# A change to a kernel

A Trainium2 kernel in Tile. Each change is traced through the code before it is run; then its result is given, and at the end why.

## The inputs

From the reference program:

~~~python
D_MODEL = 1024
BATCH = 1
SEQ = 512
DEPTH = 1
A_HEADS = 8
A_GROUPS = 2
A_HPG = A_HEADS // A_GROUPS
HEAD_DIM = 64
A_WIDTH = A_HEADS * HEAD_DIM
KV_WIDTH = A_GROUPS * HEAD_DIM
CMP_BLOCK = 32
CMP_STRIDE = 16
CMP_HIDDEN = 128
SLC_BLOCK = 64
SLC_TOP_N = 16
WINDOW = 512
Q_BLOCK = 128
ROPE_THETA = 10000.0
FORCE_SCORE = 1e30
B_HEADS = 4
B_KDIM = 128
B_VDIM = 128
B_FWIDTH = B_HEADS * B_KDIM
B_WIDTH = B_HEADS * B_VDIM
CHUNK = 64
NORM_EPS = 1e-5
IN_SPLITS = (A_WIDTH,
             6 * KV_WIDTH,
             A_HEADS * 3,
             A_WIDTH,
             B_FWIDTH,
             B_FWIDTH,
             B_WIDTH,
             B_WIDTH,
             D_MODEL,
             D_MODEL)
IN_WIDTH = sum(IN_SPLITS)
SPLIT_POINTS = tuple(int(v) for v in np.cumsum(IN_SPLITS)[:-1])
kernel_name = "nsa_hgrn2_gated_parallel_deepnorm"
_drawn_inputs = setup_inputs
def setup_inputs(seed: int = 0) -> dict:
    key = jax.random.key(seed)
    ks = jax.random.split(key, 20)
    beta = (8 * DEPTH) ** -0.25
    nrm = lambda k, shape, s: jax.random.normal(k, shape, jnp.float32) * s
    return {
        "x": nrm(ks[0], (BATCH, SEQ, D_MODEL), 1.0),
        "w_in": nrm(ks[1], (DEPTH, D_MODEL, IN_WIDTH), D_MODEL ** -0.5),
        "b_in": nrm(ks[2], (DEPTH, IN_WIDTH), 0.01),
        "pe_cmp_k": nrm(ks[3], (DEPTH, CMP_BLOCK, HEAD_DIM), 0.1),
        "w_cmp_k1": nrm(ks[4], (DEPTH, CMP_BLOCK * HEAD_DIM, CMP_HIDDEN), (CMP_BLOCK * HEAD_DIM) ** -0.5),
        "w_cmp_k2": nrm(ks[5], (DEPTH, CMP_HIDDEN, HEAD_DIM), CMP_HIDDEN ** -0.5),
        "pe_cmp_v": nrm(ks[6], (DEPTH, CMP_BLOCK, HEAD_DIM), 0.1),
        "w_cmp_v1": nrm(ks[7], (DEPTH, CMP_BLOCK * HEAD_DIM, CMP_HIDDEN), (CMP_BLOCK * HEAD_DIM) ** -0.5),
        "w_cmp_v2": nrm(ks[8], (DEPTH, CMP_HIDDEN, HEAD_DIM), CMP_HIDDEN ** -0.5),
        "hgrn_lb_logits": nrm(ks[9], (DEPTH + 1, B_FWIDTH), 0.1),
        "hgrn_norm_g": 1.0 + nrm(ks[10], (DEPTH, B_WIDTH), 0.01),
        "w_branch_a": nrm(ks[11], (DEPTH, A_WIDTH, D_MODEL), beta * A_WIDTH ** -0.5),
        "w_branch_b": nrm(ks[12], (DEPTH, B_WIDTH, D_MODEL), beta * B_WIDTH ** -0.5),
        "w_out": nrm(ks[13], (DEPTH, D_MODEL, D_MODEL), beta * D_MODEL ** -0.5),
        "ln_g": 1.0 + nrm(ks[14], (DEPTH, D_MODEL), 0.01),
        "ln_b": nrm(ks[15], (DEPTH, D_MODEL), 0.01),
    }
def setup_inputs(seed=0):
    import zlib
    import numpy as np
    out = dict(_drawn_inputs(seed))
    spreads = {}
    factors = {'b_in': 8.0,
     'pe_cmp_k': 8.0,
     'w_cmp_k1': 8.0,
     'w_cmp_k2': 8.0,
     'pe_cmp_v': 8.0,
     'w_cmp_v1': 5.123,
     'w_cmp_v2': 4.009,
     'hgrn_lb_logits': 8.0,
     'hgrn_norm_g': 8.0,
     'w_branch_a': 2.974,
     'ln_g': 5.75,
     'ln_b': 5.727}
    for name, (base, spread) in spreads.items():
        noise = np.random.default_rng([zlib.crc32(name.encode()), seed]).standard_normal(out[name].shape)
        drawn = base * np.exp(spread * noise) if base else spread * noise
        out[name] = __import__('jax').numpy.asarray(drawn.astype(out[name].dtype))
    for name, factor in factors.items():
        out[name] = (out[name] * factor).astype(out[name].dtype)
    return out
~~~

## The kernel

This version passes the check below. Parts that the changes do not touch are left out, as marked.

~~~python
from contextlib import ExitStack
import numpy as np
import concourse.bass as bass
import concourse.tile as tile
from concourse import mybir
from concourse._compat import with_exitstack
F32 = mybir.dt.float32
F32R = mybir.dt.float32r
I32 = mybir.dt.int32
AF = mybir.ActivationFunctionType
ALU = mybir.AluOpType
AX = mybir.AxisListType
S = 512
DM = 1024
P = 128
KT = DM // P
# ... lines 17 to 23 stand in the diff
    0, 512, 1280, 1304, 1816, 2328, 2840, 3352, 3864, 4888)
C_END = 5912
_COLS = {"kcmp": C_KV, "vcmp": C_KV + 128, "kslc": C_KV + 256, "v0": C_KV + 384,
         "kwin": C_KV + 512, "v1": C_KV + 640}
# ... lines 28 to 34 stand in the diff
NB = 4 + len(M_TILES)
NV, PV = 256 + 24, 320
BRANCH = [("b", 0), ("b", 2), ("b", 4), ("a", 0), ("a", 2), ("b", 6), ("a", 4), ("a", 6)]
def _columns(name):
# ... lines 39 to 42 left out
O_LB = NB
O_NG = O_LB + 8
O_PEK = O_NG + 4
O_PEV = O_PEK + 16
# ... lines 47 to 57 stand in the diff
        for run in list(self.runs):
            if run[1] <= self.now:
                wait = next(run[0], None)
                if wait is None:
                    self.runs.remove(run)
                else:
                    run[1] = self.now + wait
        for work in self.late:
# ... lines 66 to 71 stand in the diff
@with_exitstack
def layer_kernel(ctx: ExitStack, tc: tile.TileContext, xT, xn, w0, wi, wf, wv, small, brow, consts,
                 w1, w2, wbr, wout, lng, lnb, out):
    nc = tc.nc
    V, A, G = nc.vector, nc.scalar, nc.gpsimd
    class T:
        @staticmethod
        def matmul(*a, **k):
            return tc.keep_in_program_order(nc.tensor.matmul(*a, **k))
        @staticmethod
        def transpose(*a, **k):
            return tc.keep_in_program_order(nc.tensor.transpose(*a, **k))
    def dma(o, i):
# ... lines 85 to 92 stand in the diff
    pst = ctx.enter_context(tc.tile_pool(name="pst", bufs=2, space=bass.MemoryType.PSUM))
    pso = ctx.enter_context(tc.tile_pool(name="pso", bufs=2, space=bass.MemoryType.PSUM))
    def T2(n=512, dt=F32):
# ... lines 96 to 101 stand in the diff
        return pa.tile([P, 512], F32, name="pa", tag="pa")
    def PS():
        return pss.tile([P, 512], F32, name="pss", tag="pss")
    def PT():
        return pst.tile([P, 512], F32, name="pst", tag="pst")
    def PO():
        return pso.tile([P, 512], F32, name="pso", tag="pso")
    def dma_act(o, i):
        tc.keep_in_program_order(A.dma_start(o, i))
    def act_set(name):
        return tc.keep_in_program_order(A.preload_act_table_set(name)).ins
    def split2(src, dst_hi, dst_lo):
        A.copy(dst_hi, src)
        V.tensor_tensor(dst_lo, src, dst_hi.bitcast(F32), ALU.subtract)
    first = T2(), T2()
    halves = slice(0, 256), slice(256, 512)
    for n in halves:
        dma(first[0][:, n], xT[:, 0, n])
        dma_act(first[1][:, n], w0[0][:, n])
# ... lines 121 to 123 left out
    warm = PO()
    for _ in range(7):
        T.matmul(warm[:, 0:128], zero, zero, start=True, stop=True)
    sml = cst.tile([P, O_END], F32, name="sml")
    con = cst.tile([P, K_SM], F32, name="con")
    xh, xl = [], []
    fps = [PO(), PO(), PS(), PS()]
    for kt in range(KT):
        xr, wr = first if kt == 0 else (T2(), T2())
        if kt:
            dma(xr, xT[:, kt])
            dma(wr, w0[kt])
        if kt == 4:
            dma(sml, small)
        h, l, wh, wl = T2(dt=F32R), T2(dt=F32R), T2(dt=F32R), T2(dt=F32R)
        xh.append(h)
        xl.append(l)
        if kt == 0:
            for n in halves:
                A.copy(h[:, n], xr[:, n])
                tc.keep_in_program_order(V.tensor_copy(wh[:, n], wr[:, n]))
                tc.keep_in_program_order(V.tensor_tensor(l[:, n], xr[:, n], h[:, n].bitcast(F32), ALU.subtract))
                tc.keep_in_program_order(V.tensor_tensor(wl[:, n], wr[:, n], wh[:, n].bitcast(F32), ALU.subtract))
            for i, j in ((0, 0), (1, 0), (0, 1), (1, 1)):
                for a, b in ((wh, h), (wh, l), (wl, h)):
                    for m in (2 * j, 2 * j + 1):
                        T.matmul(fps[m][:, halves[i]], a[:, 128 * m:128 * m + 128], b[:, halves[i]],
                                 start=i == 0 and a is wh and b is h, stop=False)
# ... lines 152 to 161 left out
    raws, parts = {}, {}
    def load(i):
        if i < len(order) and i not in raws:
            raws[i] = strm.tile([P, 1024], F32, name="wraw", tag="wraw")
            dma(raws[i], wf[i] if i < len(M_TILES) else wbr[i - len(M_TILES)])
    def split(i):
        if i < len(order) and i not in parts:
            hi = strm.tile([P, 1024], F32R, name="whi", tag="whi")
            lo = strm.tile([P, 1024], F32R, name="wlo", tag="wlo")
            split2(raws[i], hi, lo)
            parts[i] = hi, lo
    for i in range(3):
        load(i)
    smask, cosT, sinT, amask = [T2() for _ in range(4)]
    dma(con, consts[:, 0:K_SM])
    for i, t in enumerate((smask, cosT, sinT, amask)):
        dma(t, consts[:, K_SM + 512 * i:K_SM + 512 * i + 512])
    ident = con[:, K_ID:K_ID + 128]
# ... lines 180 to 184 left out
    ones = cst.tile([P, 32], F32, name="ones")
    G.memset(ones, 1.0 / 128.0)
    hbias = cst.tile([P, NB], F32, name="hbias")
    epst = cst.tile([P, 1], F32, name="epst")
    G.memset(epst, EPS)
    V.tensor_scalar(hbias, sml[:, 0:NB], 0.5, None, ALU.mult)
    attn_sb = [T2() for _ in range(4)]
    for t in attn_sb:
        G.memset(t, 0.0)
    kcB = cst.tile([P, 32], F32, name="kcB")
    vv = cst.tile([P, 4, 2, 256], F32R, name="vv")
    asum = cst.tile([P, 4, 512], F32, name="asum")
    vcB = cst.tile([P, 128], F32, name="vcB")
    split(0)
    sig_f = []
    for m in range(4):
        s = T2()
        A.activation(s, fps[m], AF.Sigmoid, bias=bias(m))
        sig_f.append(s)
    split(1)
    weave = _Weave()
    def proj(name):
        i = M_INDEX[name]
        load(i + 3)
        split(i + 2)
        hi, lo = parts[i]
        ps = PA()
        for kt in range(KT):
            if kt % 2 == 0:
                weave.tick()
            c = slice(128 * kt, 128 * kt + 128)
# ... lines 216 to 274 stand in the diff
        ps = PA()
        for kt in range(KT):
            if kt % 2 == 0:
                weave.tick()
            T.matmul(ps, xh[kt][:, c], wis[kt][0], start=kt == 0, stop=False)
            T.matmul(ps, xh[kt][:, c], wis[kt][1], start=False, stop=False)
            T.matmul(ps, xl[kt][:, c], wis[kt][0], start=False, stop=kt == KT - 1)
        v = T2()
        tc.keep_in_program_order(V.tensor_tensor(v, ps, bri, ALU.add))
        vi.append(v)
    vtail = []
    def split_vtail():
        for k in range(2):
            raw, hi, lo = T2(NV), T2(NV, F32R), T2(NV, F32R)
            dma(raw, wv[k])
            split2(raw, hi, lo)
            vtail.append((hi, lo))
    def proj_v():
        i = M_INDEX["v0"]
        load(i + 3)
        split(i + 2)
        load(i + 4)
        for tt in range(4):
            c = slice(128 * tt, 128 * tt + 128)
            ps = PA()
            for kt in range(KT):
                if kt % 4 == 0:
                    weave.tick()
                if kt < 6:
                    n = slice(PV * (kt % 3), PV * (kt % 3) + NV)
                    hi, lo = (t[:, n] for t in parts[i + kt // 3])
                else:
                    hi, lo = vtail[kt - 6]
                T.matmul(ps[:, 0:NV], xh[kt][:, c], hi, start=kt == 0, stop=False)
                T.matmul(ps[:, 0:NV], xh[kt][:, c], lo, start=False, stop=False)
                T.matmul(ps[:, 0:NV], xl[kt][:, c], hi, start=False, stop=kt == KT - 1)
            v = T2(NV)
            tc.keep_in_program_order(V.tensor_tensor(v, ps[:, 0:NV], brv, ALU.add))
            vd = vv[:, tt].rearrange("p b (g c) -> p b g c", c=64)
            v4 = v[:, 0:256].rearrange("p (b g c) -> p b g c", b=2, c=64)
            split2(v4, vd[:, :, 0:4:3], vd[:, :, 1:3])
            G.tensor_copy(gat[:, tt], v[:, 256:NV])
            vts.append(vv[:, tt])
        gates()
        split(i + 3)
    def silu_tile(name):
        ps, m = proj(name)
        s, dst = T2(), T2()
        A.activation(s, ps, AF.Sigmoid, bias=bias(m))
# ... lines 324 to 326 left out
        ps, m = proj(name)
        r = T2()
        A.activation(r, ps, AF.Identity, bias=bias(m))
# ... lines 330 to 333 left out
        ps = PT()
# ... lines 335 to 354 left out
    def hgrn(h):
# ... lines 356 to 365 left out
        eb, e1, e2 = T2(), T2(), T2()
# ... lines 367 to 388 left out
        ps = transpose4(e2, 3)
# ... lines 390 to 394 left out
        at = attn_sb[h]
# ... lines 396 to 405 left out
        st = T2()
# ... lines 407 to 424 left out
    def hgrn_norm():
        while len(osq) < 4:
            yield 1
        yield D["n0"]
        pm = PS()
# ... lines 430 to 432 left out
        V.tensor_scalar(rs, pm, EPS, None, ALU.add)
        yield D["n1"]
# ... lines 435 to 438 left out
        exps.append(act_set("exp_and_others"))
        rms = []
        for h in range(4):
            rms.append(T2())
            for b in range(4):
                dma(rms[h][32 * b:32 * b + 32], rs[32 * h:32 * h + 32])
            yield 3
        yield D["n2"] - 9
        for h in range(4):
            while "zb%d" % h not in zs:
                yield 1
            o = osq[h][0]
            G.tensor_tensor(o, o, rms[h], ALU.mult)
# ... lines 452 to 454 left out
            split2(o, *ob[h])
            yield 1
    def cmp_hidden(a, de):
        tt = T2()
        for g in range(2):
            for r in range(2):
                dma(tt[64 * r:64 * r + 64, 256 * g:256 * g + 256],
# ... lines 462 to 464 left out
        for t in mvv:
            G.memset(t[:, :, :, 31], 0.0)
        yield D["c0"]
        pe = sml[:, (O_PEK, O_PEV)[a]:(O_PEK, O_PEV)[a] + 16]
        ttv = tt.rearrange("p (g n e) -> p g n e", g=2, e=8)
        for jh in range(2):
            V.tensor_tensor(mvv[jh][:, :, :, 0:31], ttv[:, :, jh:jh + 31].rearrange("p g n e -> p e g n"),
                            pe[:, 8 * jh:8 * jh + 8].unsqueeze(2).unsqueeze(3).to_broadcast([P, 8, 2, 31]),
                            ALU.add)
        mvs[a] = mv
    mvs, ready = [None, None], set()
    def cmp_kv():
# ... lines 477 to 482 stand in the diff
                T.matmul(hp[64 * a:64 * a + 64, 0:128], mvs[a][j // 8][:, 64 * (j % 8):64 * (j % 8) + 64],
                         w1s[a][j // 4][:, 128 * (j % 4):128 * (j % 4) + 128], start=j == 0, stop=j == 15)
            if j == 7:
                yield 1
        he, hs = T2(128), T2(128)
        A.activation(he, hp[:, 0:128], AF.Exp, scale=-1.0)
        V.tensor_scalar(he, he, 1.0, None, ALU.add)
# ... lines 490 to 495 stand in the diff
        V.tensor_copy(hT[:, 0:64], ps[:, 0:64])
# ... lines 497 to 502 stand in the diff
            T.matmul(ps[:, 64 + 64 * g:128 + 64 * g], hT[:, 64 + 128 * g:192 + 128 * g], w2s[:, 128:192],
                     start=False, stop=g == 1)
        for g in range(2):
            V.tensor_copy(kcB[64 * g:64 * g + 64], ps[64 * g:64 * g + 64, 32 * g:32 * g + 32])
        A.copy(vcB, ps[:, 64:192])
        ready.add("cmp")
    gat = cst.tile([P, 4, 24], F32, name="gat")
    gv = gat.rearrange("p i (h b) -> p i h b", b=3)
    def gates():
        gflat = gat.rearrange("p i c -> p (i c)")
        A.activation(gflat, gflat, AF.Exp, scale=-1.0)
        V.tensor_scalar(gflat, gflat, 1.0, 2.0, ALU.add, ALU.mult)
        V.reciprocal(gflat, gflat)
        V.tensor_tensor(gv[:, :, :, 0], gv[:, :, :, 0], rvalid.unsqueeze(2).to_broadcast([P, 4, 8]), ALU.mult)
        ready.add("gates")
    def rope(raw):
        rot, r = T2(), T2()
        for b in range(4):
            dma(rot[32 * b:32 * b + 32], raw[32 * (b ^ 1):32 * (b ^ 1) + 32])
        V.tensor_tensor(r, raw, cosT, ALU.mult)
        return r, rot
    KH = cst.tile([P, 2, 512], F32R, name="kh")
    KL = cst.tile([P, 2, 512], F32R, name="kl")
    def keys(br, raw):
        r, rot = rope(raw)
        yield D["r0"]
        V.tensor_tensor(rot, rot, sinT, ALU.mult)
        V.tensor_tensor(r, r, rot, ALU.add)
        split2(r, KH[:, br], KL[:, br])
        ready.add("keys%d" % br)
    QAB = {}
    def queries(m, q):
        r, rot = rope(q)
        yield D["r0"]
        V.tensor_tensor(rot, rot, sinT, ALU.mult)
        V.tensor_tensor(r, r, rot, ALU.add)
        QAB[m] = T2(dt=F32R), T2(dt=F32R)
# ... lines 540 to 547 stand in the diff
                gs = slice(64 * g, 64 * g + 64)
                T.matmul(pg[g][32 * m:32 * m + 32], kcB[gs], qraw[m][gs], start=True, stop=True)
        sT = T2(), T2()
        A.copy(sT[0], pg[0])
        V.tensor_copy(sT[1], pg[1])
        yield D["p2"]
# ... lines 554 to 559 stand in the diff
        V.tensor_tensor(s.rearrange("p (i m n) -> p i m n", i=4, n=32),
                        ps.rearrange("p (i m n) -> p i m n", i=4, n=32),
                        cmask.unsqueeze(2).to_broadcast([P, 4, 4, 32]), ALU.add)
        mx = SM(16, "mx")
        V.tensor_reduce(mx, s3, AX.X, ALU.max)
        V.tensor_tensor(s3, s3, mx.unsqueeze(2).to_broadcast([P, 16, 32]), ALU.subtract)
        A.activation(s, s, AF.Exp, scale=0.125)
        yield D["p0"]
        while "gates" not in ready:
            yield 1
        V.tensor_reduce(mx, s3, AX.X, ALU.add)
        V.reciprocal(mx, mx)
        mxm = mx.rearrange("p (i m) -> p i m", i=4)
# ... lines 573 to 649 stand in the diff
                rows = slice(32 * m, 32 * m + 32)
                T.matmul(pc[m][64 * g:64 * g + 64], vcB[rows, 64 * g:64 * g + 64], PTc[g][rows],
# ... lines 652 to 747 stand in the diff
                yield 1
            r = asum[:, m]
            V.tensor_tensor(r, r, zs["za%d" % m], ALU.mult)
            oa[m] = T2(dt=F32R), T2(dt=F32R)
            split2(r, *oa[m])
            yield 1
    oa = [None] * 4
    vi, vts, wis = [], [], []
    bri, brv = T2(), T2(NV)
    dma(bri, brow[:, 0:512].to_broadcast([P, 512]))
    dma(brv, brow[:, 512:512 + NV].to_broadcast([P, NV]))
    qs = []
    for m in range(4):
        his = T4()
        for kt in (2 * m, 2 * m + 1):
            raw, hi, lo = T2(), his[:, kt % 2], T2(dt=F32R)
            dma(raw, wi[kt])
            split2(raw, hi, lo)
# ... lines 766 to 772 stand in the diff
            dma(w1s[a][j], w1[a, :, 512 * j:512 * j + 512])
    nat = act_set("natural_log_exp_and_others")
    with tc.issue_after(nat):
        lower_bounds()
        for h in range(4):
            k, lf = T2(), T2()
            fg = sig_f[h]
            V.tensor_scalar(fg, fg, oml[:, h:h + 1], lb[:, h:h + 1], ALU.mult, ALU.add)
            V.tensor_scalar(k, fg, -1.0, 1.0, ALU.mult, ALU.add)
            A.activation(lf, fg, AF.Ln)
            klf[h] = k, lf
    exps.append(act_set("exp_and_others"))
    def cmp_tile(a, name):
        ps, m = proj(name)
# ... lines 787 to 789 left out
        weave.start(cmp_hidden(a, de))
    qraw = []
    def q_tile(m):
        qraw.append(evac("q%d" % m))
        weave.start(queries(m, qraw[m]))
    for t in range(4):
        weave.start(hgrn(t), D["h0"])
        proj_i(t)
    for name in SEQ:
        if name[1:] == "cmp":
            cmp_tile("kv".index(name[0]), name)
            if name[0] == "v":
                weave.start(cmp_kv())
            continue
        if name[0] == "k":
            weave.start(keys(int(name == "kwin"), evac(name)))
            continue
        if name[0] == "q":
            m = int(name[1])
            if m == 0:
                split_vtail()
            q_tile(m)
            if m == 1:
# ... lines 813 to 825 stand in the diff
            A.activation(t, ps, AF.Tanh, bias=hbias[:, m:m + 1], scale=0.5)
        V.scalar_tensor_tensor(z, t, 1.0, z, ALU.add, ALU.mult)
        zs[name] = z
    wo, woraw = [], {}
    def load_out(kt):
        if 0 <= kt < 8:
            woraw[kt] = [T2(), T2()]
            for hf in range(2):
                dma(woraw[kt][hf], wout[kt, :, 512 * hf:512 * hf + 512])
    def minus_mean(src, scale=1.0):
        s = SM(2, "rsum")
        for hf in range(2):
            A.activation(src[hf], src[hf], AF.Identity, scale=scale, accum_out=s[:, hf:hf + 1])
        nm = SM(1, "nm")
        V.tensor_scalar(nm, s[:, 0:1], s[:, 1:2], -1.0 / DM, ALU.add, ALU.mult)
        return nm
# ... lines 842 to 844 left out
    def split_out(kt):
        hl = [(T2(dt=F32R), T2(dt=F32R)) for _ in range(2)]
        nm = wmean[kt]
        for raw, (hi, lo) in zip(woraw[kt], hl):
            A.activation(hi, raw, AF.Identity, bias=nm)
            V.scalar_tensor_tensor(lo, raw, nm, hi.bitcast(F32), ALU.add, ALU.subtract)
        wo.append(hl)
# ... lines 852 to 855 left out
            split_out(n)
        if 0 <= n + 1 < 8:
            mean_out(n + 1)
    gm = {}
# ... lines 860 to 866 stand in the diff
            out_ahead(2 * i + "ab".index(c) - 16)
    y, rb = [], {}
    lg, lbn = [T2(), T2()], [T2(), T2()]
    for n, (mix, m0) in enumerate(BRANCH):
        i = len(M_TILES) + n
        load(i + 3)
        split(i + 2)
        hi, lo = parts[i]
        if mix == "a" and m0 == 0:
            weave.drain()
        for m in (m0, m0 + 1):
            ps = (PA, PS)[m % 2]()
            for kt in range(4):
                if kt % 2 == 0:
                    weave.tick()
                o4 = (oa if mix == "a" else ob)[kt]
                c = slice(512 * (m - m0) + 128 * kt, 512 * (m - m0) + 128 * kt + 128)
                T.matmul(ps, hi[:, c], o4[0], start=kt == 0, stop=False)
                T.matmul(ps, hi[:, c], o4[1], start=False, stop=False)
                T.matmul(ps, lo[:, c], o4[0], start=False, stop=kt == 3)
            r = T2()
            V.scalar_tensor_tensor(r, gm["g%s%d" % (mix, m)], 1.0, ps, ALU.add, ALU.mult)
            if mix == "b":
                rb[m] = r
            else:
                V.tensor_tensor(r, r, rb[m], ALU.add)
                hl = T2(dt=F32R), T2(dt=F32R)
                split2(r, *hl)
                y.append(hl)
        out_ahead(n)
    for hf in range(2):
        n = slice(512 * hf, 512 * hf + 512)
# ... lines 899 to 905 stand in the diff
        nm = minus_mean(res[tt], ALPHA)
        for hf in range(2):
            A.activation(res[tt][hf], res[tt][hf], AF.Identity, bias=nm)
    eye, r2h, r2l = T2(128, F32R), T2(256, F32R), T2(256, F32R)
    rlast = res[3][1][:, 256:512]
    V.tensor_copy(eye, ident)
    A.activation(r2h, rlast, AF.Identity, scale=2.0)
    V.scalar_tensor_tensor(r2l, rlast, 2.0, r2h.bitcast(F32), ALU.mult, ALU.subtract)
    def outputs(ps, tt, hf, a, b):
        c = slice(128 * tt, 128 * tt + 128)
        for kt in range(8):
            hi, lo = wo[kt][hf]
            T.matmul(ps, y[kt][0][:, c], hi[:, a:b], start=kt == 0, stop=False)
            T.matmul(ps, y[kt][0][:, c], lo[:, a:b], start=False, stop=False)
            T.matmul(ps, y[kt][1][:, c], hi[:, a:b], start=False, stop=kt == 7)
            yield kt
    for tt in range(3):
        bst = SM(12, "bst")
        xr = res[tt]
        bank = (PT, PO, PA)[tt]
        pso_ = bank(), bank()
        runs = [outputs(pso_[hf], tt, hf, 0, 512) for hf in range(2)]
        if tt == 0:
            for _ in zip(*runs):
                pass
        for hf in range(2):
            for _ in runs[hf]:
                pass
            V.scalar_tensor_tensor(xr[hf], pso_[hf], 0.5, xr[hf], ALU.mult, ALU.add)
            V.bn_stats(bst[:, 6 * hf:6 * hf + 6], xr[hf])
            V.tensor_tensor(xr[hf], xr[hf], lg[hf], ALU.mult)
        ag = SM(2, "ag")
        V.bn_aggr(ag, bst[:, 0:12])
        rs = SM(1, "rs")
        with tc.issue_after(nat):
            A.activation(rs, ag[:, 1:2], AF.Sqrt, bias=epst)
        V.reciprocal(rs, rs)
        for hf in range(2):
            V.scalar_tensor_tensor(xr[hf], xr[hf], rs[:, 0:1], lbn[hf], ALU.mult, ALU.add)
            dma(out[128 * tt:128 * tt + 128, 512 * hf:512 * hf + 512], xr[hf])
    xr, ss, junk = res[3], SM(4, "ss"), T2()
    for u, (hf, a, b) in enumerate(((0, 0, 512), (1, 0, 256))):
        ps = PS()[:, 0:b - a]
        for _ in outputs(ps, 3, hf, a, b):
            pass
        V.scalar_tensor_tensor(xr[hf][:, a:b], ps, 0.5, xr[hf][:, a:b], ALU.mult, ALU.add)
        A.activation(junk[:, 0:b - a], xr[hf][:, a:b], AF.Square, accum_out=ss[:, u:u + 1])
        V.tensor_tensor(xr[hf][:, a:b], xr[hf][:, a:b], lg[hf][:, a:b], ALU.mult)
    V.tensor_scalar(ss[:, 0:1], ss[:, 0:1], 1.0 / DM, EPS, ALU.mult, ALU.add)
    V.scalar_tensor_tensor(ss[:, 1:2], ss[:, 1:2], 1.0 / DM, ss[:, 0:1], ALU.mult, ALU.add)
    ps = PT()[:, 0:256]
    run = outputs(ps, 3, 1, 256, 512)
    next(run)
    T.matmul(ps, eye, r2h, start=False, stop=False)
    T.matmul(ps, eye, r2l, start=False, stop=False)
    for _ in run:
# ... lines 962 to 967 left out
    for hf, a, b, store in ((0, 0, 512, dma), (1, 0, 256, dma_act), (1, 256, 512, dma)):
# ... lines 969 to 988 left out
def kernel(**inputs):
    import concourse.bacc as _bacc
    from concourse.bass_utils import run_bass_kernel_spmd as _run
# ... lines 992 to 995 left out
    w0 = np.ascontiguousarray(w[:, C_F:C_F + 512].reshape(8, 128, 512))
    wi = np.ascontiguousarray(w[:, C_I:C_I + 512].reshape(8, 128, 512))
    wf = np.zeros((len(M_TILES), 128, 8, 128), f32)
# ... lines 999 to 1001 left out
    for m, name in enumerate(M_TILES):
        c = _columns(name)
        wf[m] = w[:, c].reshape(8, 128, 128).transpose(1, 0, 2)
# ... lines 1005 to 1007 left out
    for j in range(2):
        t = wf[M_INDEX["v%d" % j]].reshape(128, 1024)
# ... lines 1010 to 1018 left out
    w1 = np.stack([a[n][0].reshape(16, 128, 128).transpose(1, 0, 2).reshape(128, 2048)
                   for n in ("w_cmp_k1", "w_cmp_v1")])
    w2 = np.concatenate([a["w_cmp_k2"][0], a["w_cmp_k2"][0], a["w_cmp_v2"][0]], axis=1)
    wb = np.stack([a["w_branch_a"][0].reshape(2, 4, 64, 1024).transpose(1, 0, 2, 3).reshape(512, 1024),
                   a["w_branch_b"][0]]).reshape(2, 4, 128, 8, 128)
    wbr = np.stack([np.concatenate([wb["ab".index(c), :, :, m + j].transpose(1, 0, 2).reshape(128, 512)
                                    for j in range(2)], axis=1) for c, m in BRANCH])
    arrays_in = dict(
        xT=xT, xn=x, w0=w0, wi=wi,
# ... lines 1028 to 1034 stand in the diff
        arrays["in_%s_dram" % name] = v
        args.append(nc.dram_tensor("in_%s_dram" % name, v.shape, mybir.dt.from_np(v.dtype),
                                   kind="ExternalInput").ap())
    args.append(nc.dram_tensor("out_0_dram", (S, DM), F32, kind="ExternalOutput").ap())
    with tile.TileContext(nc) as tc:
# ... lines 1040 to 1042 left out
~~~

## The check

Each version is built for the chip and then run in the instruction-level simulator with its race detector on. The run must end, and the outputs must be finite and agree with the reference within bounds. A version can fail by a data race, a semaphore race, a deadlock, NaN or inf, wrong values, a read of memory that it has not written, or a refusal by the build. The simulator fills memory that was never written with NaN and refuses most reads of bytes that still belong to an earlier tile. Tile gives a tile its slot at its first write; tiles of one tag take their slots in the order in which the code first writes them, while other ready work may be reordered; a deadlock over slots is found when the kernel is built.

## Change 1, to the kernel above

~~~diff
--- before.py
+++ after.py
@@ -17,7 +17,6 @@
 NEG = -1.0e30
 ALPHA = 2.0 ** 0.25
 EPS = 1e-5
-ROWS, LAST = "ga1", "gb2"
 AHEAD = 1
 FIRST = 2.0 ** -64
 C_Q, C_KV, C_G, C_ZA, C_QB, C_F, C_I, C_ZB, C_GA, C_GB = (
@@ -28,7 +27,7 @@
 for _n, _c, _k in (("qb", C_QB, 4), ("q", C_Q, 4), ("zb", C_ZB, 4), ("za", C_ZA, 4),
                    ("ga", C_GA, 8), ("gb", C_GB, 8)):
     _COLS.update({"%s%d" % (_n, _i): _c + 128 * _i for _i in range(_k)})
-SEQ = "kcmp vcmp kslc kwin q0 q1 v zb0 q2 zb1 q3 zb2 zb3 za0 za1 za2 za3".split()
+SEQ = "kslc q0 kwin q1 v q2 q3 kcmp vcmp zb0 zb1 zb2 zb3 za0 za1 za2 za3".split()
 M_TILES = ("qb0 qb1 qb2 qb3 " + " ".join(SEQ).replace(" v ", " v0 v1 ") + " "
            "ga0 gb0 ga1 gb1 ga2 gb2 ga3 gb3 ga4 gb4 ga5 gb5 ga6 gb6 ga7 gb7").split()
 M_INDEX = {n: i for i, n in enumerate(M_TILES)}
@@ -47,11 +46,11 @@
 O_END = O_PEV + 16
 K_ID, K_TRI, K_CM, K_RV, K_SM, K_COS, K_SIN, K_MASK, K_END = (
     0, 128, 256, 384, 388, 900, 1412, 1924, 2436)
-D = dict(h0=8, h2=4, h3=6, h4=2, h5=8, h6=4, n0=3, n1=2, n2=9, c0=1, c1=6, c2=7, c3=7,
-         r0=5, p0=4, p1=9, p2=1, b0=2, a0=3, a1=0, a3=1, a4=1, a5=1, s0=15, s2=0, s3=1, a6=1, v0=2, v1=3, v2=2, v3=3, w0=2, w1=1, w2=2, w3=4, a7=2, a8=1)
+D = dict(h0=8, h2=4, h3=6, h4=2, h5=8, h6=4, n0=3, n1=2, n2=9, c0=1, c1=6, c2=7, c3=7, r0=5, p0=4, p1=9, p2=1,
+         s0=10, s2=0, s3=1, v0=10, v1=10, v2=9, v3=11, e0=4, e1=3, t0=2, t1=4, t2=3, t3=1, t4=2, a5=1)
 class _Weave:
     def __init__(self):
-        self.now, self.runs, self.late, self.edge = 0, [], [], 0
+        self.now, self.runs, self.late, self.held = 0, [], [], 0
     def start(self, chain, delay=0):
         self.runs.append([chain, self.now + delay])
     def tick(self):
@@ -66,6 +65,10 @@
             work()
         self.late.clear()
         self.now += 1
+    def claim(self, ticks):
+        while self.now < self.held:
+            yield 1
+        self.held = self.now + ticks
     def drain(self):
         while self.runs:
             self.tick()
@@ -85,8 +88,10 @@
         tc.keep_in_program_order(nc.sync.dma_start(o, i))
     cst = ctx.enter_context(tc.tile_pool(name="cst", bufs=1))
     strm = ctx.enter_context(tc.tile_pool(name="strm", bufs=3))
-    t2 = ctx.enter_context(tc.tile_pool(name="t2", bufs=63))
-    t4 = ctx.enter_context(tc.tile_pool(name="t4", bufs=4))
+    t2 = ctx.enter_context(tc.tile_pool(name="t2", bufs=57))
+    t4 = ctx.enter_context(tc.tile_pool(name="t4", bufs=3))
+    big = ctx.enter_context(tc.tile_pool(name="big", bufs=1))
+    turn = ctx.enter_context(tc.tile_pool(name="turn", bufs=1))
     sm = ctx.enter_context(tc.tile_pool(name="sm", bufs=8))
     pa = ctx.enter_context(tc.tile_pool(name="pa", bufs=2, space=bass.MemoryType.PSUM))
     pss = ctx.enter_context(tc.tile_pool(name="pss", bufs=2, space=bass.MemoryType.PSUM))
@@ -96,6 +101,8 @@
         return t2.tile([P, n], dt, name="t2", tag="t2")
     def T4():
         return t4.tile([P, 2, 512], F32R, name="t4", tag="t4")
+    def BIG():
+        return big.tile([P, 4096], F32, name="big", tag="big")
     def SM(n, name):
         return sm.tile([P, n], F32, name="sm_" + name, tag="sm")
     def PA():
@@ -216,59 +223,6 @@
             T.matmul(ps, hi[:, c], xh[kt], start=kt == 0, stop=False)
             T.matmul(ps, hi[:, c], xl[kt], start=False, stop=False)
             T.matmul(ps, lo[:, c], xh[kt], start=False, stop=kt == KT - 1)
-        return ps, 4 + i
-    LOWER, UPPER, FULL = slice(0, 64), slice(64, 128), slice(0, 128)
-    narrow, half = [False], {}
-    ORDER = mybir.DependencyInfo(mybir.DependencyClass.Sync, mybir.DependencyReason.DATA)
-    def hand_over(*last):
-        step = tc.keep_in_program_order(G.nop()).ins
-        for m in last:
-            tc.add_manual_dep(step, m.ins.name, ORDER, reason="last product in the rows before")
-        return step
-    def take(step, m):
-        tc.add_manual_dep(m.ins, step.name, ORDER, reason="one bank, other rows of the array")
-    def proj_any(name):
-        return (proj, proj_rows)[M_INDEX[ROWS] <= M_INDEX[name] <= M_INDEX[LAST]](name)
-    def product(ps, i, kt, x, r, start, stop):
-        w, b = parts[i][x == 2], (xh, xl)[x == 1]
-        return T.matmul(ps, w[r, 128 * kt:128 * kt + 128], b[kt][r], start=start, stop=stop)
-    def products3(ps, i, kt):
-        for x in range(3):
-            product(ps, i, kt, x, FULL, kt == 0 and x == 0, kt == KT - 1 and x == 2)
-    def proj_rows(name):
-        i = M_INDEX[name]
-        load(i + 3)
-        split(i + 2)
-        if i not in half:
-            half[i] = PA()
-            for kt in range(4):
-                if kt % 2 == 0:
-                    weave.tick()
-                products3(half[i], i, kt)
-            narrow[0] = True
-        ps = half.pop(i)
-        weave.edge = weave.now
-        if i == M_INDEX[LAST]:
-            narrow[0] = False
-            for kt in range(4, KT):
-                if kt % 2 == 0:
-                    weave.tick()
-                products3(ps, i, kt)
-            return ps, 4 + i
-        weave.tick()
-        nxt = half[i + 1] = PA()
-        for q in range(8):
-            if q == 4:
-                step = hand_over(one, two)
-            if q in (2, 4, 6):
-                weave.tick()
-            lo, up = (LOWER, UPPER) if q < 4 else (UPPER, LOWER)
-            for x in range(3):
-                one = product(ps, i, 4 + q % 4, x, lo, False, q == 7 and x == 2)
-                two = product(nxt, i + 1, q % 4, x, up, q == 0 and x == 0, False)
-                if q == 4 and x == 0:
-                    take(step, one)
-                    take(step, two)
         return ps, 4 + i
     def proj_i(tt):
         c = slice(128 * tt, 128 * tt + 128)
@@ -477,6 +431,7 @@
         yield D["c1"]
         while None in mvs:
             yield 1
+        yield from weave.claim(5)
         hp = PS()
         for j in range(16):
             for a in range(2):
@@ -490,6 +445,7 @@
         V.reciprocal(he, he)
         V.tensor_tensor(hs, hp[:, 0:128], he, ALU.mult)
         yield D["c2"]
+        yield from weave.claim(2)
         ps = PT()
         T.transpose(ps[:, 0:128], hs, ident)
         hT = T2()
@@ -497,6 +453,7 @@
         V.tensor_copy(hT[:, 64:320].rearrange("p (g r n) -> p g r n", g=2, r=4),
                       ps[:, 64:128].rearrange("p (g n) -> p g n", g=2).unsqueeze(2).to_broadcast([P, 2, 4, 32]))
         yield D["c3"]
+        yield from weave.claim(2)
         ps = PT()
         T.matmul(ps[:, 0:64], w2s[:, 0:128], hT[:, 0:64], start=True, stop=False)
         for g in range(2):
@@ -540,8 +497,9 @@
         split2(r, *QAB[m])
     PTc = {}
     def cmp_scores():
-        while "cmp" not in ready:
-            yield 1
+        while "cmp" not in ready or len(qraw) < 4:
+            yield 1
+        yield from weave.claim(2)
         pg = PS(), PS()
         for m in range(4):
             for g in range(2):
@@ -554,6 +512,7 @@
         for g in range(2):
             weave.start(cmp_probs(g, sT[g]), 2 * g)
     def cmp_probs(g, src):
+        yield from weave.claim(2)
         ps = transpose4(src)
         s = T2()
         s3 = s.rearrange("p (x n) -> p x n", n=32)
@@ -573,77 +532,118 @@
         V.tensor_tensor(mxm, mxm, gv[:, :, 4 * g:4 * g + 4, 0], ALU.mult)
         V.tensor_tensor(s3, s3, mx.unsqueeze(2).to_broadcast([P, 16, 32]), ALU.mult)
         yield D["p1"]
+        yield from weave.claim(2)
         ps = transpose4(s)
         PTc[g] = T2()
         A.copy(PTc[g], ps)
     units = [(i, brs) for i in range(3, -1, -1) for brs in (((0,), (1,)) if i >= 2 else ((0, 1),))]
-    probs, pv_at = {}, [0]
-    slot, alone = [-1, 0], [False]
-    def visit(i):
-        if weave.now != slot[0]:
-            if narrow[0]:
-                if (weave.now - weave.edge) % D["w%d" % i]:
-                    return False
-            elif weave.now < slot[1]:
-                return False
-        slot[:] = weave.now, weave.now + D["v%d" % i]
-        return True
+    turned, spent, finished, accs = [0], [0], [0], {}
+    blocks = []
     def attn_scores():
-        while not {"keys0", "keys1", "gates"} <= ready or len(QAB) < 4:
-            yield 1
+        blocks.append(BIG())
         for u, (i, brs) in enumerate(units):
             n, nb = 128 * (i + 1), len(brs)
-            mn, den, ts = SM(8 * nb, "mn"), SM(8 * nb, "dn"), ([], [])
-            for ms in ((0, 1), (2, 3)) if u == 0 else ((0,), (1,), (2,), (3,)):
-                while u - pv_at[0] > 1 + (ms[0] == 0) or not visit(i):
+            for ms in ((0, 1, 2, 3),) if i == 0 else ((0, 1), (2, 3)):
+                while not {"keys%d" % b for b in brs} <= ready or not set(ms) <= set(QAB):
                     yield 1
-                dsts, alone[0] = {}, u > 0
+                yield from weave.claim(D["e0"])
+                nm = len(ms)
+                mn, den, ts = SM(2 * nm * nb, "mn"), SM(2 * nm * nb, "dn"), {}
+                dsts = {}
                 for z, m in enumerate(ms):
-                    if i or z == 0:
-                        pg = (PS(), PS()) if z == 0 else (PT(), PT())
+                    if i or z % 2 == 0:
+                        pg = (PS(), PS()) if z < nm // 2 else (PT(), PT())
                     qh, ql = (t[:, 128 * i:128 * i + 128] for t in QAB[m])
                     for s, (q, k) in enumerate(((qh, KH), (qh, KL), (ql, KH))):
                         for ab in range(2):
                             r = slice(64 * ab, 64 * ab + 64)
-                            d = dsts[m, ab] = pg[ab][:, 256 * z * (i == 0):][:, 0:nb * n]
+                            d = dsts[m, ab] = pg[ab][:, 256 * (z % 2) * (i == 0):][:, 0:nb * n]
                             if nb == 1:
                                 kk = k[r, brs[0], 0:n]
                             else:
                                 d, kk = d.rearrange("p (b k) -> p b k", b=2), k[r, :, 0:n]
                             T.matmul(d, q[r], kk, start=s == 0, stop=s == 2)
                 def masked(ms=ms, dsts=dsts, mn=mn, den=den, ts=ts, n=n, nb=nb):
-                    for m in ms:
+                    for z, m in enumerate(ms):
                         for ab in range(2):
-                            p = T2()
+                            p = ts[m, ab] = T2()
                             for x in range(nb):
-                                c, h = slice(n * x, n * x + n), 4 * nb * ab + nb * m + x
+                                c, h = slice(n * x, n * x + n), (ab * len(ms) + z) * nb + x
                                 V.tensor_tensor_reduce(out=p[:, c], in0=dsts[m, ab][:, c], in1=amask[:, 512 - n:512],
                                                        op0=ALU.add, op1=ALU.min, scale=-0.125, scalar=3.0e38,
                                                        accum_out=mn[:, h:h + 1])
                                 A.activation(p[:, c], p[:, c], AF.Exp, bias=mn[:, h:h + 1], scale=-1.0,
                                              accum_out=den[:, h:h + 1])
-                            ts[ab].append(p)
                 weave.late.append(masked)
-                yield D["a6"] * len(ms)
-            yield D["a0"]
-            V.reciprocal(den, den)
-            den3 = den.rearrange("p (h b) -> p h b", b=nb)
-            V.tensor_tensor(den3, den3, gv[:, i, :, 1 + brs[0]:1 + brs[0] + nb], ALU.mult)
+                weave.start(soften(u, ms, ts, den), D["e1"])
+                yield D["v%d" % i]
+    def soften(u, ms, ts, den):
+        i, brs = units[u]
+        n, nb, nm = 128 * (i + 1), len(brs), len(ms)
+        while "gates" not in ready:
+            yield 1
+        V.reciprocal(den, den)
+        den4 = den.rearrange("p (g m b) -> p g m b", g=2, m=nm)
+        gate = gv[:, i, :, 1 + brs[0]:1 + brs[0] + nb].rearrange("p (g m) b -> p g m b", g=2)
+        V.tensor_tensor(den4, den4, gate[:, :, ms[0]:ms[0] + nm], ALU.mult)
+        for ab in range(2):
+            for z, m in enumerate(ms):
+                for x in range(nb):
+                    c, h = slice(n * x, n * x + n), (ab * nm + z) * nb + x
+                    if z % 2:
+                        A.mul(ts[m, ab][:, c], ts[m, ab][:, c], den[:, h:h + 1])
+                    else:
+                        V.tensor_scalar(ts[m, ab][:, c], ts[m, ab][:, c], den[:, h:h + 1], None, ALU.mult)
+        yield D["t0"]
+        while turned[0] < u:
+            yield 1
+        nst = nb * (i + 1)
+        view = blocks[0].rearrange("p (c h s) -> p c h s", h=8, s=32)
+        for ab in range(2):
+            for m in ms:
+                V.transpose(view[:, 0:4 * nst, 4 * ab + m], ts[m, ab][:, 0:128 * nst].rearrange("p (c s) -> p c s", s=32))
+        if ms[-1] == 3:
+            yield D["t3"]
+            while spent[0] < u:
+                yield 1
+            w = turn.tile([P, 4096], F32R, name="turn", tag="turn")
+            to = w.bitcast(F32)[:, 0:1024 * nst].rearrange("p (c a x) -> p c a x", a=4, x=256)
+            of = blocks[0][:, 0:1024 * nst].rearrange("p (c b x) -> p c b x", b=4, x=256)
+            for a in range(4):
+                for b in range(4):
+                    dma(to[32 * b:32 * b + 32, :, a], of[32 * a:32 * a + 32, :, b])
+            turned[0] = u + 1
+            yield D["t1"]
+            for st in range(nst):
+                weave.start(values(u, st, w[:, 1024 * st:1024 * st + 1024]), D["t4"] * st)
+    def values(u, st, wf):
+        i, brs = units[u]
+        br, j = brs[st // (i + 1)], st % (i + 1)
+        hi = T4().rearrange("p b n -> p (b n)")
+        split2(wf.bitcast(F32), hi, wf)
+        yield D["t2"]
+        if (br, j) == (0, 0):
+            accs[i] = PO(), PO()
+        for ab in range(2):
+            for k, t in enumerate((hi, wf)):
+                T.matmul(accs[i][ab], vts[j][:, br, 128 * ab:128 * ab + 128],
+                         t.rearrange("p (a g x) -> p a g x", a=4, g=2)[:, :, ab],
+                         start=(br, j) == (0, 0) and k == 0, stop=(br, j) == (1, i) and k == 1)
+        if st == (i + 1) * len(brs) - 1:
+            spent[0] += 1
+        if (br, j) == (1, i):
+            acc, o = accs[i], T2()
             for ab in range(2):
-                for m in range(4):
-                    for x in range(nb):
-                        c, k = slice(n * x, n * x + n), slice(4 * nb * ab + nb * m + x, 4 * nb * ab + nb * m + x + 1)
-                        if m % 2:
-                            A.mul(ts[ab][m][:, c], ts[ab][m][:, c], den[:, k])
-                        else:
-                            V.tensor_scalar(ts[ab][m][:, c], ts[ab][m][:, c], den[:, k], None, ALU.mult)
-                probs[u, ab] = ts[ab]
-    def attn_values():
+                own, other = slice(64 * ab, 64 * ab + 64), slice(64 - 64 * ab, 128 - 64 * ab)
+                A.copy(o[own], acc[ab][other])
+                V.tensor_tensor(o[own], o[own], acc[ab][own], ALU.add)
+            dst = asum[:, :, 128 * i:128 * i + 128].rearrange("p m (a s) -> p a m s", a=4)
+            V.tensor_tensor(dst, dst, o.rearrange("p (a m s) -> p a m s", a=4, m=4), ALU.add)
+            finished[0] += 1
+    def attn_sum():
         while len(PTc) < 2:
             yield 1
-        for _ in range(6):
-            if weave.now != slot[0] or not alone[0]:
-                yield 1
+        yield from weave.claim(3)
         pc = [PO(), PO(), PT(), PT()]
         for g in range(2):
             for m in range(4):
@@ -652,96 +652,8 @@
                          start=True, stop=True)
         for m in (2, 3, 0, 1):
             (A.copy, V.tensor_copy)[m % 2](asum[:, m], pc[m])
-        yield 1
-        accs, prev, owed, flip = {}, [], [], [0]
-        def operands(it, ab, k, r):
-            i, br, j, pts = it
-            return accs[i][ab], vts[j][r, br, 128 * ab:128 * ab + 128], pts[k][r, ab]
-        def bank(it):
-            if it[1:3] == (0, 0):
-                accs[it[0]] = PO(), PO()
-            return it[1:3] == (0, 0), it[1:3] == (1, it[0])
-        def whole(it):
-            begin, end = bank(it)
-            for ab in range(2):
-                for k in range(2):
-                    T.matmul(*operands(it, ab, k, FULL), start=begin and k == 0, stop=end and k == 1)
-            finish(it)
-        def row_half(it, q, step=None):
-            begin, end = (bank(it)[0], False) if step is None else (False, it[1:3] == (1, it[0]))
-            for k in range(2):
-                ms = []
-                for ab in range(2):
-                    ms.append(T.matmul(*operands(it, ab, k, UPPER if q ^ ab else LOWER), start=begin and k == 0,
-                                       stop=end and k == 1))
-                    if step and k == 0:
-                        take(step, ms[-1])
-            return ms
-        def first(it):
-            owed.append((it, 1 - flip[0], hand_over(*row_half(it, flip[0]))))
-            flip[0] ^= 1
-        def second():
-            row_half(*owed[0])
-            finish(owed.pop()[0])
-        def finish(it):
-            i, br, j, pts = it
-            if (br, j) == (1, i):
-                acc, o = accs[i], T2()
-                for ab in range(2):
-                    own, other = slice(64 * ab, 64 * ab + 64), slice(64 - 64 * ab, 128 - 64 * ab)
-                    A.copy(o[own], acc[ab][other])
-                    V.tensor_tensor(o[own], o[own], acc[ab][own], ALU.add)
-                dst = asum[:, :, 128 * i:128 * i + 128]
-                V.tensor_tensor(dst, dst, o.rearrange("p (m q) -> p m q", m=4), ALU.add)
-        for u, (i, brs) in enumerate(units):
-            n = 128 * (i + 1)
-            while (u, 1) not in probs or len(vts) < 4:
-                yield 1
-            yield D["a1"]
-            steps = [(x, j) for x in range(len(brs)) for j in range(i + 1)]
-            for at in (steps,) if i == 0 and not narrow[0] else [[s] for s in steps]:
-                while not visit(i):
-                    yield 1
-                done = []
-                for x, j in at:
-                    k = slice(n * x + 128 * j, n * x + 128 * j + 128)
-                    pq = (PS(), PS()) if done else (PT(), PT())
-                    for ab in range(2):
-                        for m in range(4):
-                            o = 256 * ab + 64 * m
-                            for h in range(2):
-                                r = slice(64 * h, 64 * h + 64)
-                                T.transpose(pq[h][:, o:o + 64], probs[u, ab][m][r, k], ident[r, r])
-                    done.append((x, j, pq))
-                if at[-1] == steps[-1]:
-                    pv_at[0] = u + 1
-                if owed:
-                    second()
-                while prev and not narrow[0]:
-                    whole(prev.pop(0))
-                for x, j, pq in done:
-                    pts = T4(), T4()
-                    for h in range(2):
-                        split2(pq[h].rearrange("p (z q) -> p z q", q=64),
-                               *(t.rearrange("p b (m h q) -> p (b m) h q", m=4, h=2)[:, :, h] for t in pts))
-                    prev.append((i, brs[x], j, pts))
-                    if narrow[0]:
-                        yield D["a7"]
-                        if owed:
-                            second()
-                        if len(prev) > 1 and narrow[0]:
-                            first(prev.pop(0))
-                    else:
-                        yield D["a3"]
-                        if len(at) > 1 and x == 0:
-                            whole(prev.pop(0))
-            if not narrow[0]:
-                yield D["a4"]
-                while owed or prev:
-                    second() if owed else whole(prev.pop(0))
-        while owed or prev:
-            yield 1
-            second() if owed else whole(prev.pop(0))
+        while finished[0] < 4:
+            yield 1
         yield D["a5"]
         for m in range(4):
             while "za%d" % m not in zs:
@@ -766,7 +678,8 @@
             wis.append((hi, lo))
         qs.append(silu_tile("qb%d" % m))
     w2s = T2(192)
-    w1s = [[T2() for _ in range(4)] for _ in range(2)]
+    w1b = BIG()
+    w1s = [[w1b[:, 2048 * a + 512 * j:2048 * a + 512 * j + 512] for j in range(4)] for a in range(2)]
     dma(w2s, w2)
     for a in range(2):
         for j in range(4):
@@ -813,13 +726,13 @@
                 weave.start(hgrn_norm(), D["s2"])
             if m == 3:
                 weave.start(cmp_scores(), D["s3"])
-                weave.start(attn_scores(), D["s0"])
-                weave.start(attn_values())
+                weave.start(attn_sum())
             continue
         if name == "v":
+            weave.start(attn_scores(), D["s0"])
             proj_v()
             continue
-        ps, m = proj_any(name)
+        ps, m = proj(name)
         z, t = T2(), T2()
         A.activation(z, ps, AF.Identity, bias=bias(m))
         with tc.issue_after(exps[-1]):
@@ -860,7 +773,7 @@
     for i in range(8):
         for c in "ab":
             name = "g%s%d" % (c, i)
-            ps, m = proj_any(name)
+            ps, m = proj(name)
             gm[name] = T2()
             with tc.issue_after(exps[-1]):
                 A.activation(gm[name], ps, AF.Tanh, bias=hbias[:, m:m + 1], scale=0.5)
@@ -899,7 +812,8 @@
         dma(lg[hf], lng[:, n].to_broadcast([P, 512]))
         dma(lbn[hf], lnb[:, n].to_broadcast([P, 512]))
     nat = act_set("sqrt_and_others")
-    res = [[T2(), T2()] for _ in range(4)]
+    resb = BIG()
+    res = [[resb[:, 1024 * tt + 512 * hf:1024 * tt + 512 * hf + 512] for hf in range(2)] for tt in range(4)]
     for tt in range(4):
         for hf in range(2):
             dma(res[tt][hf], xn[128 * tt:128 * tt + 128, 512 * hf:512 * hf + 512])
@@ -1028,7 +942,7 @@
         wf=wf.reshape(len(M_TILES), 128, 1024), wv=wv[6:], small=small, brow=brow, consts=_constants(),
         w1=w1, w2=w2, wbr=wbr, wout=a["w_out"][0].reshape(8, 128, 1024),
         lng=a["ln_g"][0:1], lnb=a["ln_b"][0:1])
-    nc = _bacc.Bacc("TRN2", target_bir_lowering=False, num_devices=1)
+    nc = _bacc.Bacc("TRN2", target_bir_lowering=False, num_devices=1, dynamic_dma_scratch_size=1024)
     arrays, args = {}, []
     for name, v in arrays_in.items():
         v = np.ascontiguousarray(v)
~~~

### Trace

1. Hunks in order.
 - ROWS and LAST go. SEQ moves kcmp and vcmp behind q3. D gets new delays; `_Weave` gets `held` and `claim`.
 - t2 goes 63 to 57 slots, t4 4 to 3. New pools `big` (1 slot, [P,4096] F32) and `turn` (1 slot, [P,4096] F32R).
 - The row-split projection (`hand_over`, `take`, `proj_rows`) goes.
 - `cmp_kv`, `cmp_scores` and `cmp_probs` get claims.
 - Attention is rewritten: `attn_scores` (PS, PT), `soften` (DVE transposes into `blocks[0]`, 16 DMAs into `turn`), `values` (T4, PO, asum), `attn_sum` (PO, PT, asum).
 - w1s and res become slices of `big` tiles. DMA scratch becomes 1024.

2. Space in bytes per partition. t2 57×2048 = 116736, t4 12288, big 16384, turn 16384, strm 3 tags×3×4096 = 36864: 198656. Printed cst tiles: vv 8192, asum 8192, kh and kl 8192, con 1552, vcB 512, gat 384, sml O_END = 86 → 344, hbias 168, kcB and ones 256, epst 4, about 27.8 KB with padding; sm 512. The sum is near 227000. The limit is 229376 − 1024 = 228352, if the scratch argument shrinks the carveout the Trainium skill describes under SBUF size. About 1.3 KB remains for cst tiles on left-out lines. The old total left about 2.4 KB, so the sum is tight and cannot be finished; nothing printed exceeds the limit.

3. Shapes in `soften`. View "p (c h s)" has 16×8×32 = 4096. nst for the units is 4, 4, 3, 3, 4, 2, so at most 16 c. The transpose works in 32×32 blocks (Trainium skill, VectorE), giving [32a+k, c, h, q]. The DMA moves rows 32a, c = 4c'+b, to rows 32b with a in the free dimension, giving keys on partitions and (a, g, m, s) free. That is the layout `values` reads with `"p (a g x)"` and adds to asum by `"p (a m s) -> p a m s"`. The indices hold. The moving operand is [P,4,128] against a 512-column output; element counts agree.

4. `split2(wf.bitcast(F32), hi, wf)`: hi is the copy, then wf becomes wf − hi in place; same bytes, same order. Sound.

5. Does the single `big` slot lock? Let tick 0 be the start of "v". `proj_v` takes ticks 0–7, q2 8–11, q3 12–15, kcmp 16–19, vcmp 20–23. `attn_scores` first runs at 10 (s0). Its first soften runs at 13 and transposes into `blocks[0]` at 15. w1b is still owed to `cmp_kv`, so those transposes wait. `cmp_kv` starts at 24, and c1 = 6 puts its products at 30 and 31. The turn DMA on the ordered sync queue comes at 28, after the `cmp_hidden` DMAs of tick 24. The first `values` products come at 36, after 31 in PE order. `cmp_kv` therefore needs nothing behind the stalled DMA among the printed lines, and the slot is freed. `resb` is written after `weave.drain()`. No cycle is seen.

6. Who writes asum first? In the old code one generator did the copies `asum[:, m]` from pc and then all additions. Now `attn_sum` does the copies and `values` does `V.tensor_tensor(dst, dst, o..., ALU.add)`. Does anything make `values` follow `attn_sum`? `values` waits on nothing in that chain: no test of PTc, none of a flag. Only the delays could order them, so they are run by hand.

7. Ticks for the unit closing i=3.
 - Unit 0: scores at 10. v3 gives 21, where QAB[3] is not yet set (`queries(3)` runs later in that tick), so 22. Soften at 25, transposes 27, DMA 28, `turned` = 1, values started at 32, products at 36, 37, 39, 41; `spent` = 1.
 - `cmp_kv` claims 5 at 30, so held = 35. Unit 1 is due at 33 and waits to 35 (held 39), then runs its second half at 46 (held 50). Soften 49, transposes 51, DMA 52 (spent is 1), values started at 56, first steps at 57, 58, 60, 62, last product at 65. There `(br, j) == (1, 3)`, so at tick 65 the code adds o into asum columns 384–511.

8. Ticks for the copies.
 - `cmp_kv`: products 30 and 31, c2 gives 38, claim at 39, c3 gives 46, where `attn_scores` claims first, so 50: ready "cmp".
 - `cmp_scores` comes earlier in the run list, sees it at 51, claims at 52, and p2 gives 53. `cmp_probs` g0 runs at 54, g1 at 56.
 - g0: p0 gives 58, p1 gives 67, where `attn_scores` has just claimed to 71; PTc[0] at 71. g1 gets its claim at 73; PTc[1] at 73.
 - `attn_sum` sees both at 74, held is 75, so pc and the asum copies come at 75.
 The copies come ten ticks after the first addition. All these chains run on the same counter, and the offset of `cmp_kv` is fixed by SEQ.

9. Could asum be filled earlier? The lines from its declaration to `split(0)` are printed: `attn_sb` gets a memset, asum gets none. No printed line writes it before tick 65. Dependencies follow program order, so the tick-65 addition reads never-written bytes, and the tick-75 copy then overwrites the whole of asum, dropping the i=3 sum as well.

10. Does pc in PO collide with open accs? accs[3] closes at 65 and accs[2] opens at 81 (unit 2: scores 58 and 67, DMA 73, values started at 77). pc at 75 falls between, so PO does not lock.

11. Forecast: the build should go through on the printed lines, with the narrow cst margin and the `big` slot as lesser doubts. The simulator should then meet the addition into asum before any write of it. That follows on every schedule, since emission order fixes it. Were the NaN read not refused, the later copy would still lose the i=3 sum, for the last 128 queries.

Verdict before the run: it reads memory that it has not written, or goes out of bounds (chance of passing: 8 in 100).

### Result

The version deadlocked.

~~~text
DeadlockException: Deadlock detected!
Tile t4_513 (needed by I-517, InstTensorCopy from kernel.py::121) is waiting for a slot of tag 't4' (without tag= or offset=, a tile's tag is its name) of pool 't4' (bufs=3); all of that tag's slots are held by t4_375, t4_421, t4_467.
If the tiles on a line above must be live at the same time, raise bufs= for their tag or give some of them another tag.
  line 953, in kernel: with tile.TileContext(nc) as tc:
~~~

## Trying a fix

The message says that t4_513 waits while t4_375, t4_421 and t4_467 hold all three slots of t4. The loop over `wi` takes `his = T4()` four times, and each `proj_i` reads all eight `wis[kt][0]`, two per tile. So no tile is free before the fourth is written; `bufs=3` set this off. The repair needs four live pairs, 16384 bytes. A fourth t4 slot costs 4096, beyond the margin of step 2, and t2 is needed late: `y` 16, `wo` 32, `lg` and `lbn` 4, `eye`, `r2h` and `r2l` 3 make 55 of 57. `turn` is idle until `soften` and holds exactly eight times 512 columns. The `asum` fault of steps 6 to 9 remains behind this one: zeros first, then additions in either order.

~~~diff
--- before.py
+++ after.py
@@ -202,4 +202,5 @@
     vv = cst.tile([P, 4, 2, 256], F32R, name="vv")
     asum = cst.tile([P, 4, 512], F32, name="asum")
+    G.memset(asum, 0.0)
     vcB = cst.tile([P, 128], F32, name="vcB")
     split(0)
@@ -652,5 +653,5 @@
                          start=True, stop=True)
         for m in (2, 3, 0, 1):
-            (A.copy, V.tensor_copy)[m % 2](asum[:, m], pc[m])
+            V.tensor_tensor(asum[:, m], asum[:, m], pc[m], ALU.add)
         while finished[0] < 4:
             yield 1
@@ -670,8 +671,8 @@
     dma(brv, brow[:, 512:512 + NV].to_broadcast([P, NV]))
     qs = []
+    his = turn.tile([P, 4096], F32R, name="turn", tag="turn")
     for m in range(4):
-        his = T4()
         for kt in (2 * m, 2 * m + 1):
-            raw, hi, lo = T2(), his[:, kt % 2], T2(dt=F32R)
+            raw, hi, lo = T2(), his[:, 512 * kt:512 * kt + 512], T2(dt=F32R)
             dma(raw, wi[kt])
             split2(raw, hi, lo)
~~~

One `turn` tile now keeps all eight high parts, and its last reader, in `proj_i`, precedes the first DMA of `soften` in program order, so the slot comes free. Space is unchanged, and `values` still has three t4 slots. The zeroed `asum` takes the sums in any order. Doubts remain over the 57 t2 slots while the transposes wait for `big`, over left-out lines, and over the PSUM order around tick 75. Chance of passing: 66 in 100.

The patched version passed the check.

The run confirms that the slots now suffice: the build orders the whole kernel, and the outputs agree (not run on a chip). The patch cures the fault and keeps the change. It gives up the two `A.copy` moves on ScalarE: all four moves out of `pc` are now additions on VectorE. The `asum` hunks were not tested alone. `pc` still takes PO between two `accs` by tick counts alone; a flag could fix that order.

## Why change 1 failed

The deciding rule, from the message and the code: tiles of one tag that are live together need as many slots, and a slot comes free only after the last access to its tile, here a read. The m = 0 tile is still read in `proj_i(3)`, while `proj_i(0)` already needs the fourth, and PE instructions keep program order. Before the change, `bufs=4` protected these lines.

On a chip. The build stops while the instructions are being ordered, so no program exists and nothing reaches a chip.

The trace in hindsight. The trace noted "t4 4 to 3" in step 1, but no step counted that tag's live tiles. Step 2 used it for bytes, step 4 checked only the order of the writes to `hi` and `wf`, and step 5 tested only the `big` slot. Step 11's "the build should go through" was the false forecast. The line `his = T4()` and the reads of `wis[kt][0]` over all `kt` were printed with the kernel.

The second fault of steps 6 to 9 follows from the printed lines: an accumulation needs its starting value earlier in program order, and `asum` had none at the first addition. Before the change, one generator made the copies and then the additions. No run showed this fault by itself, since the build stopped first. The patched version removes it by the memset and by additions in place of the copies. Step 11 ranked it first, although a slot deadlock is met at build time, before any simulated read.

To carry over. When a change lowers a pool's `bufs`, count for every user of the tag, the untouched ones too, how many tiles must be live at the same time, each until its last access, and compare that with the new count.
